# A change to a kernel

A Trainium2 kernel in Tile for eight cores. Each change is traced through the code before it is run; then its result is given, and at the end why.

## The inputs

From the reference program:

~~~python
D_MODEL = 1024
BATCH = 1
SEQ = 128
DEPTH = 1
DEC_BATCH = 1
DEC_SEQ = 512
PAST_LEN = 128
GRID_W = 64
N_FOUR_GROUPS = 4
FOUR_GROUP = 128
FOUR_W = N_FOUR_GROUPS * FOUR_GROUP
N_HEADS = 4
HEAD_K = 128
HEAD_V = 128
HGRN_K_W = N_HEADS * HEAD_K
HGRN_V_W = N_HEADS * HEAD_V
D_FF = 2816
CHUNK = 32
N_MOD = 9
EPS = 1e-6
IN_COLS = FOUR_W + 3 * HGRN_K_W + 2 * HGRN_V_W + 2 * D_MODEL
kernel_name = "hybrid_fnet_hgrn2_macaron_diffusion_step"
_drawn_inputs = setup_float32
def setup_float32(seed: int = 0) -> dict:
    key = jax.random.key(0)
    ks = jax.random.split(key, 17)
    n = jax.random.normal
    f32 = jnp.float32
    return {
        "x_prompt": n(ks[0], (BATCH, SEQ, D_MODEL), f32),
        "x_sample": n(ks[1], (DEC_BATCH, DEC_SEQ, D_MODEL), f32),
        "state_hgrn": 0.5 * n(ks[2], (DEC_BATCH, DEPTH, 2, N_HEADS, HEAD_K, HEAD_V), f32),
        "c": n(ks[3], (DEC_BATCH, D_MODEL), f32),
        "c_ctx": n(ks[4], (D_MODEL,), f32),
        "w_mod": 0.5 * D_MODEL ** -0.5 * n(ks[5], (DEPTH, D_MODEL, N_MOD * D_MODEL), f32),
        "b_mod": 0.01 * n(ks[6], (DEPTH, N_MOD * D_MODEL), f32),
        "norm_pre": 1.0 + 0.05 * n(ks[7], (DEPTH, 3, D_MODEL), f32),
        "norm_post": 1.0 + 0.05 * n(ks[8], (DEPTH, 3, D_MODEL), f32),
        "ffn_w_in": D_MODEL ** -0.5 * n(ks[9], (DEPTH, 2, D_MODEL, 2 * D_FF), f32),
        "ffn_w_out": D_FF ** -0.5 * n(ks[10], (DEPTH, 2, D_FF, D_MODEL), f32),
        "w_in": D_MODEL ** -0.5 * n(ks[11], (DEPTH, D_MODEL, IN_COLS), f32),
        "w_four": FOUR_W ** -0.5 * n(ks[12], (DEPTH, FOUR_W, D_MODEL), f32),
        "hgrn_gain": 1.0 + 0.05 * n(ks[13], (DEPTH, HGRN_V_W), f32),
        "w_hgrn": HGRN_V_W ** -0.5 * n(ks[14], (DEPTH, HGRN_V_W, D_MODEL), f32),
        "w_out": D_MODEL ** -0.5 * n(ks[15], (DEPTH, D_MODEL, D_MODEL), f32),
        "lb_logits": 0.5 * n(ks[16], (DEPTH + 1, 2, HGRN_K_W), f32),
    }
def setup_float32(seed=0):
    import zlib
    import numpy as np
    out = dict(_drawn_inputs(seed))
    spreads = {}
    factors = {'state_hgrn': 8.0, 'norm_post': 3.451, 'hgrn_gain': 6.248}
    for name, (base, spread) in spreads.items():
        noise = np.random.default_rng([zlib.crc32(name.encode()), seed]).standard_normal(out[name].shape)
        drawn = base * np.exp(spread * noise) if base else spread * noise
        out[name] = __import__('jax').numpy.asarray(drawn.astype(out[name].dtype))
    for name, factor in factors.items():
        out[name] = (out[name] * factor).astype(out[name].dtype)
    return out
def setup_inputs():
    return {k: jnp.asarray(v).astype(jnp.bfloat16) for k, v in setup_float32(0).items()}
~~~

## The kernel

This version passes the check below. Parts that the changes do not touch are left out, as marked.

~~~python
import numpy as np
import concourse.bass as bass
from concourse import mybir
AF = mybir.ActivationFunctionType
ALU = mybir.AluOpType
BF = mybir.dt.bfloat16
F32 = mybir.dt.float32
I32 = mybir.dt.int32
GROUPS = [list(range(8))]
D = 1024
KT = 8
FF = 352
HT = [(0, 128), (128, 128), (256, 96)]
EPS = 1e-6
LEVELS = (64, 32, 16)
SHARE = {
    "W1": "W0", "hT30": "hT10", "hT31": "hT11", "ttok0": "hT10", "ttok1": "hT11", "wo2": "wmB", "wh": "wlg",
    "rcv0_01": "rcv0", "rcv1_01": "rcv1", "rcv0_11": "rcv2", "rcv1_11": "rcv3",
    "rcv0_02": "rcv0", "rcv1_02": "rcv1", "rcv0_12": "rcv2", "rcv1_12": "rcv3", "ya0": "wmB", "ya1": "W0",
    "th": "x00", "lf": "x01", "cc_": "x10", "ct": "x11", "dg0": "x02", "dg1": "x12", "gsnd": "snd0",
    "Dl0": "junk", "Dl1": "junk2", "Dl2": "xo", "ma0": "G1", "mb0": "A2", "ma1": "B2", "sall": "wq", "yr": "k2", "orc": "kf",
    "wmA": "am", "yo0": "xo", "yo1": "wz", "b30x": "b10x", "b31x": "b11x", "osnd": "Eq", "ysnd": "uT",
}
BLK = (0, 1, 3, 4)
def input_shard_spec():
    allax = ("core_a", "core_b", "hbm")
    return {
        "ffn_w_out": (None, None, allax, None),
        "state_hgrn": (None, None, "hbm", ("core_a", "core_b"), None, None),
        "lb_logits": (None, "hbm", ("core_a", "core_b")),
    }
def _tables():
    w = np.arange(512)
    r, c = w // 64, w % 64
    th = 2 * np.pi * ((np.outer(r, r) % 8) / 8.0 + (np.outer(c, c) % 64) / 64.0)
    cl, sl = np.cos(th) / 16, np.sin(th) / 16
    n = np.arange(128)
    thp = 2 * np.pi * (np.outer(n, n) % 128) / 128.0
# ... lines 39 to 42 left out
    for h in range(2):
        half = slice(64 * h, 64 * h + 64)
        ch[h, :, 64 * h:64 * h + 64] = cp[:, half] / 16
        ch[h, :, 128 + 64 * h:192 + 64 * h] = -sp[:, half] / 16
    masks = np.zeros((2, 128, 4, 128))
    s, t = np.meshgrid(np.arange(128), np.arange(128), indexing="ij")
    for li, L in enumerate(LEVELS):
# ... lines 50 to 59 left out
BLK = (0, 1, 3, 4)
class Plan:
    def __init__(self):
        self.ev, self.tasks, self.pe, self.dve, self.n = {}, [], 0.0, 0.0, 0
        self.fill = None
    def spawn(self, gen, bias=0.0, at=0.0):
        self.n += 1
        t = {"g": gen, "ready": at, "bias": bias, "n": self.n, "want": None}
        self.tasks.append(t)
        self._next(t)
    def _next(self, t):
        try:
            w = next(t["g"])
            t["want"] = w if isinstance(w, str) else tuple(w) + (0, 0, 0, True)[len(w):]
        except StopIteration:
            self.tasks.remove(t)
    def done(self, name, lat=0.0):
        self.ev[name] = self.now + lat
    def run(self):
        while self.tasks:
# ... lines 80 to 100 left out
            else:
# ... lines 102 to 107 left out
                if dve:
                    self.dve = max(self.dve, end + (0.2 if pe else 0) if wait else st) + dve
                    if wait:
                        end = max(end, self.dve)
# ... lines 112 to 114 left out
def kernel(tc, ins, outs):
    with tc.manual_schedule():
        _kernel(tc, ins, outs)
def _kernel(tc, ins, outs):
# ... lines 119 to 122 left out
    d_tok = nc.inline_tensor(bf(tok), "t_tok")
# ... lines 124 to 131 left out
    V, A_, P_, T_ = nc.vector, nc.scalar, nc.gpsimd, nc.tensor
    plan = Plan()
# ... lines 134 to 136 left out
    with pool as sb, psb as pb, psd as pd:
        cnt = [0]
        def S(shape, dt=BF, name=None, tag=None, bufs=None):
            cnt[0] += 1
            nm = name or f"t{cnt[0]}"
            kw = {}
            if bufs is not None:
                kw["bufs"] = bufs
            return sb.tile(shape, dt, name=nm, tag=tag or SHARE.get(nm, nm), **kw)
        def big(dt=F32):
            cnt[0] += 1
            return pb.tile([128, 512 if dt == F32 else 1024], dt, name=f"big{cnt[0]}", tag="big")
        def mm(o, l, r, st, sp):
            T_.matmul(o, lhsT=l, rhs=r, start=st, stop=sp)
        def flat(t):
            return t[:].rearrange("p a b -> p (a b)")
        cspecs, copen, K = [], {}, {}
        def coll(name, shapes):
            cspecs.append((name, shapes))
        def cadvance():
            if not cspecs:
                copen.clear()
                return
            name, shapes = cspecs.pop(0)
            tiles = [S(sh, dt, nm) for sh, dt, nm in shapes]
            cm = tc.collective(replica_groups=GROUPS, shared_outs=[t[:] for t in tiles], sems=len(tiles))
            cc = cm.__enter__()
            copen.update(name=name, cm=cm, cc=cc, tiles=tiles, i=0)
        def csend(name, src, pat, gather):
            assert copen["name"] == name, (copen["name"], name)
            i, cc, tl = copen["i"], copen["cc"], copen["tiles"]
            kw = {"repeat" if gather else "rearrange": pat}
            inc = cc.remote_dma_broadcast_einops(tl[i][:], src, remote_sem=cc.sems[i], **kw)
            cc.wait_inc(cc.sems[i], inc, acquire=[tl[i][:]])
            copen["i"] += 1
            if copen["i"] == len(tl):
                copen["cm"].__exit__(None, None, None)
                cadvance()
            return tl[i]
        coll("mA", [([128, 8, 4], F32, "mAe")])
        for b in range(2):
            coll(f"f1{b}", [([128, 8, 4, 40], BF, f"rcv{i}_{b}1") for i in range(2)])
            if b == 0:
                coll("mB", [([128, 8, 14], F32, "mBe")])
        for b in range(2):
            coll(f"h2{b}", [([128, 8, KT, 40], BF, f"hT2{b}")])
        coll("gab", [([128, 8, 2, 80], BF, "grc")])
        coll("y", [([128, 8, 80], BF, "yr")])
        coll("o", [([128, 8, 80], BF, "orc")])
        for b in range(2):
            coll(f"h3{b}", [([128, 8, KT, 40], BF, f"hT3{b}")])
        for b in range(2):
            coll(f"f2{b}", [([128, 8, 4, 40], BF, f"rcv{i}_{b}2") for i in range(2)])
            if b == 0:
                coll("kv", [([128, 8, 128], BF, "sall")])
        for b in range(2):
            coll(f"out{b}", [([40, 8, D], BF, f"ya{b}")])
        cadvance()
        onesd = S([128, 128], BF, "onesd")
        V.memset(onesd[:], 0.5 / D)
        warm = pd.tile([128, 512], F32, name="warm", tag="warm")
        def fill(n):
            for _ in range(n):
                mm(warm[:, 0:128], onesd[:], onesd[:], True, True)
        plan.fill = fill
        ld = nc.sync.dma_start
# ... lines 203 to 226 left out
        def load_ffn(i, split, mid=lambda: None):
            src = ins["ffn_w_in"][0, i].rearrange("(k p) c -> p k c", p=128)
            W = K.pop("W2t") if i else S([128, 2 * KT * FF + 3 * D], BF, f"W{i}")
# ... lines 230 to 233 left out
            def inp(j):
                ld(wg[:, n * j:n * j + n, :], src[:, n * j:n * j + n, bass.ds(pid * FF, FF)])
                ld(wu[:, n * j:n * j + n, :], src[:, n * j:n * j + n, bass.ds(pid * FF + 2816, FF)])
            inp(0)
            def rest():
                for j in range(1, split):
                    inp(j)
                mid()
                ld(wo[:, 0:2, :], ins["ffn_w_out"][0, i, 0:256, :].rearrange("(t p) c -> p t c", p=128))
                ld(wo[0:96, 2, :], ins["ffn_w_out"][0, i, 256:352, :])
            return (wg, wu, wo), rest
        def mid():
            for t in range(3):
                ld(xs[1, t][0][:], xs[1, t][1])
        W1, w1rest = load_ffn(0, 2, mid)
        def gate(t):
            P_.memset(t[0:1, 0, 0:1], 0.0)
        onesh = S([128, 128], BF, "onesh")
# ... lines 252 to 272 left out
        def newton(u, n, nm, rows=128):
            y, a, h = (S([rows, n], F32, nm + c) for c in "yah")
            V.tensor_scalar(y[:].bitcast(I32), u.bitcast(I32), -0.5, float(0x5F3759DF - 0x400000), ALU.mult, ALU.add)
            V.tensor_tensor(a[:], y[:], y[:], op=ALU.mult)
            V.tensor_tensor(a[:], a[:], u, op=ALU.mult)
            V.scalar_tensor_tensor(out=h[:], in0=a[:], scalar=1.5, in1=a[:], op0=ALU.subtract, op1=ALU.mult)
            V.scalar_tensor_tensor(out=y[:], in0=a[:], scalar=1.5, in1=y[:], op0=ALU.subtract, op1=ALU.mult)
            V.scalar_tensor_tensor(out=h[:], in0=a[:], scalar=1.5, in1=h[:], op0=ALU.subtract, op1=ALU.mult)
            V.scalar_tensor_tensor(out=y[:], in0=h[:], scalar=1.5, in1=y[:], op0=ALU.subtract, op1=ALU.mult)
            return y
# ... lines 283 to 287 left out
        A_.activation(cond[:, :, 0], pB[:, 8:16], AF.Silu)
        def mods(p, w, i):
            for k in range(KT):
                mm(p[:, 2 * i:2 * i + 2], w[:, k, 128 * i:128 * i + 128], cond[:, k, :], k == 0, k == KT - 1)
        def mods_send(p, nt, nm):
            own = S([128, nt * 2], F32, nm + "o")
            V.tensor_copy(own[:], p[:, 0:2 * nt])
            return csend(nm, own[:], "R p f -> S p R f", True)
        def mods2(ev, nt, base, nm):
            md = S([128, 8 * nt, 2], F32, nm + "m")
            V.tensor_tensor(md[:], ev[:].rearrange("p r (i t) -> p (r i) t", t=2),
                            prm[:, base:base + 8 * nt].unsqueeze(2).to_broadcast([128, 8 * nt, 2]), op=ALU.add)
            return md
        junk = S([128, D], BF, "junk")
        junk2 = S([128, D], BF, "junk2")
        def sumsq(b, t):
            x_, n = xs[b, t][0], 128 if t < 2 else 64
            if t == 1:
                V.scalar_tensor_tensor(out=junk2[0:n, :], in0=x_[:], scalar=1.0, in1=x_[:], op0=ALU.mult,
                                       op1=ALU.mult, accum_out=ssb[b][0:n, t:t + 1])
            else:
                A_.activation(junk[0:n, :], x_[:], AF.Square, accum_out=ssb[b][0:n, t:t + 1])
        def scale_x(b):
            u = S([128, 3], F32, f"su{b}")
            V.tensor_scalar(u[:], ssb[b][:], 0.5 / D, 0.5 * EPS, ALU.mult, ALU.add)
            r = newton(u[:], 3, f"rn{b}")
            for t in range(3):
                x_, n = xs[b, t][0], 128 if t < 2 else 64
                V.tensor_scalar(x_[:], x_[:], r[0:n, t:t + 1], None, ALU.mult)
        sumsq(0, 0)
        pmA = big()
        fill(12)
        mods(pmA, wmA, 0)
        mods(pmA, wmA, 1)
        evA = mods_send(pmA, 2, "mA")
        P_.memset(W1[0][0:1, 4, 0:1], 0.0)
        w1rest()
        xo = S([80, D], BF, "xo")
        for b in range(2):
            ld(xo[40 * b:40 * b + 32, :], ins["x_sample"][0, bass.ds(pid * 32 + 256 * b, 32), :])
            ld(xo[40 * b + 32:40 * b + 40, :], ins["x_prompt"][0, bass.ds(pid * 8 + 64 * b, 8), :])
        wmB = S([128, KT, 896], BF, "wmB")
        for j in range(2):
            ld(wmB[:, 4 * j:4 * j + 4, :], wm[:, 4 * j:4 * j + 4, bass.ds(pid * 896 + 2048, 896)])
        dirt = S([128, 5], F32, "dirt")
        ld(dirt[:], d_dir[bass.ds(dr, 1), :, :].rearrange("a p c -> p (a c)"))
        wi = ins["w_in"][0].rearrange("(k p) c -> p k c", p=128)
        wz, wq, wv, wu_ = (S([128, KT, 128], BF, n_) for n_ in ("wz", "wq", "wv", "wu_"))
        wgab = S([128, KT, 256], BF, "wgab")
        maskt = S([128, 4, 128], BF, "maskt")
        st0 = S([128, 128], BF, "st0")
        tch = S([128, 256], BF, "tch")
        ttokp = S([128, 256], BF, "ttokp")
        wlg = S([128, KT, 512], BF, "wlg")
        ttok = [S([128, 2, 1024], BF, f"ttok{i}") for i in range(2)]
        wo2 = S([128, KT, D], BF, "wo2")
        wh = S([128, 4, D], BF, "wh")
        wf = S([128, 4, D], BF, "wf")
        sumsq(0, 1)
        sumsq(0, 2)
        fill(20)
        pA = big(BF)
        T_.transpose(pA[:, 0:126], rowsA[:, :], ident[0:126, 0:126])
        prm = S([128, 126], F32, "prm")
# ... lines 352 to 355 left out
        KORD = ((0, 0), (1, 0), (0, 1), (1, 1), (0, 2), (1, 2), (2, 0), (2, 1))
        def x_transposes(b, ks, pt, t):
            x_, n = xs[b, t][0], 128 if t < 2 else 64
            for j, k in enumerate(ks):
                T_.transpose(pt[:, 320 * j + 128 * t:320 * j + 128 * t + n], x_[:, 128 * k:128 * k + 128], ident[0:n, 0:n])
        def x_evac(b, k, pt, j):
            h = hT1[b]
            for ty, o, i_ in ((1, h[:, k, :, 0:32], pt[:, 320 * j:320 * j + 256].rearrange("p (a b) -> p a b", a=8)),
                              (0, h[:, k, :, 32:40], pt[:, 320 * j + 256:320 * j + 320].rearrange("p (a b) -> p a b", a=8))):
                if k not in K3[1]:
                    V.tensor_scalar(o, i_, a1[:, k, ty:ty + 1], sh1[:, k, ty:ty + 1], ALU.mult, ALU.add)
                else:
                    A_.activation(o, i_, AF.Identity, scale=a1[:, k, ty:ty + 1], bias=sh1[:, k, ty:ty + 1])
        fill(12)
        pts = [big(BF) for _ in K3]
        for t in range(3):
            for ks_, pt in zip(K3, pts):
# ... lines 373 to 375 left out
        def pre_coef(sc, i, nm):
            a = S([128, KT, 2], F32, nm)
            V.scalar_tensor_tensor(out=a[:], in0=sc, scalar=1.0,
                                   in1=prm[:, 72 + 8 * i:80 + 8 * i].unsqueeze(2).to_broadcast([128, KT, 2]),
                                   op0=ALU.add, op1=ALU.mult)
            return a
        a1 = pre_coef(sc1, 0, "a1")
        def h1cols(b):
            return lambda k: hT1[b][:, k, :, :].rearrange("p a b -> p (a b)")
        def ffn_task(nm, b, mv, W, first=None, wait=None):
# ... lines 386 to 389 left out
            def flush():
                while pend:
                    pend.pop(0)()
            def silu(pg, m):
                sg = S([128, 320], BF, tag="sg", bufs=2)
                A_.activation(sg[0:m, :], pg[0:m, 0:320], AF.Silu)
                return sg
            def gate_up(pu, sg, t, m):
                hd = S([128, 320], BF, tag=f"hid{t}", bufs=2)
                V.tensor_tensor(hd[0:m, :], pu[0:m, 0:320], sg[0:m, :], op=ALU.mult)
                hid.append(hd)
            for t, (c0, m) in enumerate(HT):
                if first and t < 2:
                    pg, pu = first[2 * t], first[2 * t + 1]
                    sg = silu(pg, m)
                else:
                    pg, pu = big(), big()
                    for w, p in ((wg, pg), (wu, pu)):
                        yield (1.31, 0, 0.4 if pend else 0, False)
                        flush()
                        for k in range(KT):
                            mm(p[0:m, 0:320], w[:, k, c0:c0 + m], mv(k), k == 0, k == KT - 1)
                        if w is wg:
                            sg = silu(pg, m)
                pend.append(lambda pu=pu, sg=sg, t=t, m=m: gate_up(pu, sg, t, m))
            for i in range(2):
                snd = S([128, 8, 4, 40], BF, tag=f"snd{i}")
                for kk in range(4):
                    k = 4 * i + kk
                    yield (0.49, 0, 0.4 if b == 0 and k % 2 == 1 or k == 0 else 0, False)
                    flush()
                    po = big()
                    for t, (c0, m) in enumerate(HT):
                        mm(po[:, 0:320], wo[0:m, t, 128 * k:128 * k + 128], hid[t][0:m, :], t == 0, t == 2)
                    e = (snd[:, :, kk, :], po[:, 0:320].rearrange("p (a b) -> p a b", a=8))
                    pend.append((lambda e=e: V.tensor_copy(*e)) if b == 0 and k % 2 == 0 else (lambda e=e: A_.copy(*e)))
                yield (0, 0)
                flush()
                if nm == "f2" and b == 0 and i == 0:
                    yield "h3s1"
                rcvs[nm, b, i] = csend(f"{nm}{b}", snd[:], "R p S a f -> S p R a f", False)
                plan.done(f"{nm}{b}{i}", 2.6 if i == 0 else 2.8)
                if b == 1 and i == 1:
                    plan.done(nm + "s")
                if nm == "f1" and b == 0 and i == 1:
                    gate(wz)
                    ld(wz[:], wi[:, :, bass.ds(head * 128 + dr * 512 + 1024, 128)])
                    ld(wq[:], wi[:, :, bass.ds(head * 128 + 512, 128)])
                    ld(wv[:], wi[:, :, bass.ds(head * 128 + 2048, 128)])
                    ld(flat(maskt), d_mask[bass.ds(dr, 1), :, :].rearrange("a p c -> p (a c)"))
                    ld(st0[:], ins["state_hgrn"][0, 0, 0, 0])
        rcvs = {}
        def add_pieces(nm, b, p, i):
            r_ = rcvs[nm, b, i]
            for R in range(8):
                mm(p[:, 0:160], ident[:], r_[:, R, :, :].rearrange("p a f -> p (a f)"), R == 0, R == 7)
        def meansq(sq, n, w, on):
            pn = big()
            mm(pn[:, 0:w], eps1[:], one1[0:1, 0:w], True, False)
            mm(pn[:, 0:w], eps2[:], one1[0:1, 0:w], False, False)
            for k in range(n):
                mm(pn[:, 0:w], on[:], sq[:, k, :] if n > 1 else sq, False, k == n - 1)
            return pn
        def residual(p_fn, parts, x, G, nm, out):
# ... lines 454 to 456 left out
            for i in range(parts):
                p = big()
                yield from p_fn(p, i)
                yield (0, 0, 0.3)
# ... lines 461 to 488 left out
        for n_, (q, j) in enumerate(KORD):
            k = K3[q][j]
            x_evac(0, k, pts[q], j)
            for t in range(2):
                c0, m = HT[t]
                for w, p in zip(W1[:2], accA[2 * t:2 * t + 2]):
                    mm(p[0:m, 0:320], w[:, k, c0:c0 + m], h1cols(0)(k), n_ == 0, n_ == KT - 1)
        xT = S([128, KT, 80], F32, "xT")
        def mod(m):
            return K["mB"][:, 8 * (m - 2):8 * (m - 1), :]
        def expand(c, nm):
            e = S([128, KT, 40], F32, nm)
            P_.tensor_copy(e[:, :, 0:32], c[:, :, 1:2].to_broadcast([128, KT, 32]))
            P_.tensor_copy(e[:, :, 32:40], c[:, :, 0:1].to_broadcast([128, KT, 8]))
            K[nm] = e
        def post_coef(g, i, f, nm):
            a = S([128, KT, 2], F32, nm)
            V.scalar_tensor_tensor(out=a[:], in0=g, scalar=f,
                                   in1=prm[:, 96 + 8 * i:104 + 8 * i].unsqueeze(2).to_broadcast([128, KT, 2]),
                                   op0=ALU.mult, op1=ALU.mult)
            return a
        dd, omd, sgn, nsgn, ndd = (dirt[:, i:i + 1] for i in range(5))
        hgain = S([128, 4], F32, "hgain")
        hl = S([128, 3], F32, "hl")
        for t in range(3):
            sumsq(1, t)
        scale_x(1)
        def second_x_task():
            yield (0, 2.8)
            for n_, ks_ in enumerate(K3):
                yield (0.55, 0)
                pt = big(BF)
                for t in range(3):
                    x_transposes(1, ks_, pt, t)
                yield (0, 0.2, 0 if n_ == 1 else 0.54 * len(ks_), False)
                for j, k in enumerate(ks_):
                    x_evac(1, k, pt, j)
            plan.done("h1B", 1.0)
        def modsB_task():
            yield "f101"
            yield (0, -2.9)
            p = big()
            for i in range(7):
                yield (0.2, 0)
                mods(p, wmB, i)
            ev = mods_send(p, 7, "mB")
            yield (0.35, 0)
            px = big(BF)
            for k in range(KT):
                T_.transpose(px[:, 80 * k:80 * k + 80], xo[:, 128 * k:128 * k + 128], ident[0:80, 0:80])
            V.tensor_copy(flat(xT), px[:, 0:640])
            V.tensor_scalar(hgain[:], prm[:, 120:124], 0.5, None, ALU.mult)
            lbd = S([128, 1], F32, "lbd")
            V.tensor_tensor(lbd[:], prm[:, 124:125], prm[:, 125:126], op=ALU.subtract)
            A_.activation(lbd[:], lbd[:], AF.Tanh, scale=0.5)
            V.tensor_scalar(hl[:, 0:1], lbd[:], -0.25, 0.25, ALU.mult, ALU.add)
            V.tensor_scalar(hl[:, 1:2], lbd[:], 0.25, 0.75, ALU.mult, ALU.add)
            V.tensor_scalar(hl[:, 2:3], lbd[:], 0.25, -0.25, ALU.mult, ALU.add)
            yield (0, 1.5)
            K["mB"] = mods2(ev, 7, 16, "mB")
            expand(post_coef(mod(2), 0, 0.5, "g1c"), "G1")
            expand(pre_coef(mod(4), 1, "a2c"), "A2")
            expand(mod(3), "B2")
            plan.done("mB", 1.5)
            yield (0, 4.0)
            expand(post_coef(mod(5), 1, 1.0, "g2c"), "G2")
            expand(pre_coef(mod(7), 2, "a3c"), "A3")
            yield (0, 4.0)
            expand(mod(6), "B3")
            expand(post_coef(mod(8), 2, 0.5, "g3c"), "G3")
        x1, h2, hT2 = [None, None], [None, None], [None, None]
        def pieces_fn(nm, b):
            def f(p, i):
                yield f"{nm}{b}{i}"
                yield (0.65, 0.2)
                add_pieces(nm, b, p, i)
            return f
        def bound1(b):
            o = [None]
            yield f"f1{b}1"
            yield "mB"
            yield from residual(pieces_fn("f1", b), 2, xT[:, :, 40 * b:40 * b + 40], K["G1"], f"b1{b}", o)
            x1[b] = o[0]
            yield from prenorm(x1[b], K["A2"], K["B2"], f"b1{b}p", o)
            h2[b] = o[0]
            if b == 0:
                yield "f1s"
            yield (0, 0)
            hT2[b] = csend(f"h2{b}", h2[b][:], "R p a f -> S p R a f", True)
            plan.done(f"h2{b}", 3.0)
            yield (0, 0.2)
            if b == 0:
                gate(wu_)
                ld(wu_[:], wi[:, :, bass.ds(head * 128, 128)])
                ld(wgab[:], wi[:, :, bass.ds(pid * 256 + 3072, 256)])
                ld(tch[:], d_ch[bass.ds(dr, 1), :, :].rearrange("a p c -> p (a c)"))
                ld(ttokp[:], d_tokp[:, :])
                ld(wlg[:], wi[:, :, 2560:3072])
            else:
                gate(ttok[0])
                for i in range(2):
                    ld(ttok[i][:], d_tok[256 * i:256 * i + 256, :].rearrange("(t p) c -> p t c", p=128))
                ld(wf[:], ins["w_four"][0].rearrange("(k p) c -> p k c", p=128))
                ld(wh[:], ins["w_hgrn"][0].rearrange("(k p) c -> p k c", p=128))
                for i in range(4):
                    ld(wo2[:, 2 * i:2 * i + 2, :], ins["w_out"][0].rearrange("(k p) c -> p k c", p=128)[:, 2 * i:2 * i + 2, :])
        th = S([128, 640], F32, "th")
        lf = S([128, 640], F32, "lf")
        qs = S([128, 640], BF, "qs")
        tq = S([128, 640], BF, "tq")
        ks = S([128, 640], BF, "ks")
        vT = S([128, 640], BF, "vT")
        uT = S([128, 640], BF, "uT")
        cc_ = S([128, 640], F32, "cc_")
        ct = S([128, 640], F32, "ct")
        vv = S([128, 640], BF, "vv")
        gsnd = S([128, 8, 2, 80], BF, "gsnd")
        def proj(w, b):
            p = big()
            h = hT2[b]
            s0, p0 = (0, 256) if b == 0 else (64, 0)
            for k in range(KT):
                mm(p[:, s0:s0 + 256], w[:, k, :], h[:, :, k, 0:32], k == 0, k == KT - 1)
            for k in range(KT):
                mm(p[:, p0:p0 + 64], w[:, k, :], h[:, :, k, 32:40], k == 0, k == KT - 1)
            return p
        def inproj_task(b):
            yield f"h2{b}"
            c = slice(320 * b, 320 * b + 320)
            yield (1.35, 0)
            p = proj(wz, b)
            A_.activation(th[:, c], p[:, 0:320], AF.Tanh, scale=0.5)
            P_.tensor_scalar(ks[:, c], th[:, c], hl[:, 2:3], hl[:, 0:1], ALU.mult, ALU.add)
            if b == 1:
                A_.activation(lf[:, c], th[:, c], AF.Ln, scale=hl[:, 0:1], bias=hl[:, 1:2])
                plan.done(f"lf{b}", 1.9)
            yield (1.35, 0)
            p = proj(wq, b)
            A_.activation(tq[:, c], p[:, 0:320], AF.Tanh, scale=0.5)
            if b == 0:
                A_.activation(lf[:, c], th[:, c], AF.Ln, scale=hl[:, 0:1], bias=hl[:, 1:2])
            if b == 0:
                plan.done(f"lf{b}", 1.9)
            yield (0, 0.5 if b == 0 else 1.0)
            yield (0, 0, 0.4, False)
            V.scalar_tensor_tensor(out=qs[:, c], in0=tq[:, c], scalar=1.0, in1=p[:, 0:320], op0=ALU.add, op1=ALU.mult)
            yield (1.35, 0)
            p = proj(wv, b)
            A_.copy(vT[:, c], p[:, 0:320])
            plan.done(f"v{b}", 0.5)
        def extra_task(b):
            yield f"v{b}"
            c = slice(320 * b, 320 * b + 320)
            yield (1.35, 0)
            p = proj(wu_, b)
            A_.copy(uT[:, c], p[:, 0:320])
            plan.done(f"u{b}", 0.5)
            for i in range(2):
                yield (1.25, 0)
                p = big()
                for k in range(KT):
                    mm(p[:, 0:320], wgab[:, k, 128 * i:128 * i + 128], hT2[b][:, :, k, :], k == 0, k == KT - 1)
                tg = S([128, 320], F32, tag="tgab", bufs=2)
                A_.activation(tg[:], p[:, 0:320], AF.Tanh, scale=0.5)
                P_.tensor_scalar(gsnd[:, :, i, 40 * b:40 * b + 40], tg[:].rearrange("p (a b) -> p a b", a=8), 0.5, 0.5, ALU.mult, ALU.add)
            if b == 1:
                yield (0, 1.0)
                K["grc"] = csend("gab", gsnd[:], "R p S a f -> S p R a f", False)
                plan.done("gab", 2.5)
        def blk(t, b, lo=0, hi=640):
            return t[:, lo:hi].rearrange("p (n b) -> p n b", b=b)
        dce = S([128, 5], F32, "dce")
        dcm = S([128, 5], F32, "dcm")
        Eq = S([128, 640], BF, "Eq")
        Ek = S([128, 640], BF, "Ek")
        q2 = S([128, 640], BF, "q2")
        k2 = S([128, 640], BF, "k2")
        kf = S([128, 640], BF, "kf")
        kb = S([128, 640], BF, "kb")
        Aa = S([128, 4, 640], BF, "am")
        dec = S([128, 5], F32, "dec")
        GR = ((0, 256), (256, 640))
        def hgrn_task(g):
            lo, hi = GR[g]
            w = hi - lo
            nb = w // 128
            b0 = lo // 128
            c = slice(lo, hi)
            def bk(t, b):
                return t[:, 0:w].rearrange("p (n b) -> p n b", b=b)
            f = w / 256
            yield f"lf{g}"
            yield (0, 0.1, 1.0 * f)
            V.tensor_tensor_scan(cc_[:, c], amask[:, c], lf[:, c], 0.0, ALU.mult, ALU.add)
            V.scalar_tensor_tensor(out=ct[:, c], in0=lf[:, c], scalar=ndd, in1=cc_[:, c], op0=ALU.mult, op1=ALU.add)
            Dl, El = [None] * 4, [None] * 4
            def level_sub(li):
                Dl[li] = S([128, 384], F32, tag=SHARE.get(f"Dl{li}", f"Dl{li}"))
                if li < 3:
                    L = LEVELS[li]
                    ref = blk(cc_, 2 * L, lo, hi)[:, :, L - 1:L].to_broadcast([128, w // (2 * L), 2 * L])
                    eng = P_ if li < 2 else V
                    eng.tensor_tensor(bk(Dl[li], 2 * L), blk(ct, 2 * L, lo, hi), ref, op=ALU.subtract)
                else:
                    ref = blk(cc_, 16, lo, hi)[:, :, 7:8].to_broadcast([128, w // 16, 16])
                    V.tensor_tensor(bk(Dl[li], 16), blk(ct, 16, lo, hi), ref, op=ALU.subtract)
                    V.tensor_scalar(Dl[li][:, 0:w], Dl[li][:, 0:w], 40.0, -40.0, ALU.min, ALU.max)
            def level_exp(li):
                E = S([128, 384], BF, tag="El", bufs=2)
                E2 = E
                if li < 3:
                    L = LEVELS[li]
                    A_.activation(bk(E, 2 * L)[:, :, 0:L], bk(Dl[li], 2 * L)[:, :, 0:L], AF.Exp, scale=-1.0)
                    A_.activation(bk(E, 2 * L)[:, :, L:], bk(Dl[li], 2 * L)[:, :, L:], AF.Exp)
                else:
                    A_.activation(E[:, 0:w], Dl[li][:, 0:w], AF.Exp, scale=sgn)
                    E2 = S([128, 384], BF, "El2")
                    A_.activation(E2[:, 0:w], Dl[li][:, 0:w], AF.Exp, scale=nsgn)
                El[li] = (E, E2)
            def level_mul(li):
                E, E2 = El[li]
                X = S([128, 384], BF, tag="Xl", bufs=2)
                Y = S([128, 384], BF, tag="Yl", bufs=2)
                V.tensor_tensor(X[:, 0:w], qs[:, c], E[:, 0:w], op=ALU.mult)
                V.tensor_tensor(Y[:, 0:w], ks[:, c], E2[:, 0:w], op=ALU.mult)
                return X, Y
            def level_mm(li, X, Y):
                pa = big()
                for n in range(nb):
                    mm(pa[:, 128 * n:128 * n + 128], Y[:, 128 * n:128 * n + 128], X[:, 128 * n:128 * n + 128], True, True)
                return pa
            def level_mask(li, pa):
                V.tensor_tensor(blk(Aa[:, li, :], 128, lo, hi), pa[:, 0:w].rearrange("p (n b) -> p n b", b=128),
                                maskt[:, li:li + 1, :].to_broadcast([128, nb, 128]), op=ALU.mult)
            level_sub(0)
            level_sub(1)
            yield (0, 0, 0.15)
            V.tensor_scalar(dce[:, b0:b0 + nb], blk(cc_, 128, lo, hi)[:, :, 127], dd, None, ALU.mult)
            V.tensor_scalar(dcm[:, b0:b0 + nb], blk(cc_, 128, lo, hi)[:, :, 127], omd, None, ALU.mult)
            for n in range(b0, b0 + nb):
                cb = slice(128 * n, 128 * n + 128)
                A_.activation(Ek[:, cb], ct[:, cb], AF.Exp, scale=nsgn, bias=dcm[:, n:n + 1])
                A_.activation(Eq[:, cb], ct[:, cb], AF.Exp, scale=sgn, bias=dce[:, n:n + 1])
            A_.activation(dec[:, b0:b0 + nb], blk(cc_, 128, lo, hi)[:, :, 127], AF.Exp)
            yield (0, 0, 0.34 * f, False)
            level_sub(2)
            yield f"v{g}"
            yield (0.2, 0)
            pvt = big(BF)
            for n in range(nb):
                T_.transpose(pvt[:, 128 * n:128 * n + 128], vT[:, lo + 128 * n:lo + 128 * n + 128], ident[:])
            yield (0, 0, 0.6 * f)
            level_sub(3)
            yield (0, 0.1, 0.42 * f)
            V.tensor_tensor(k2[:, c], ks[:, c], Ek[:, c], op=ALU.mult)
            V.tensor_tensor(q2[:, c], qs[:, c], Eq[:, c], op=ALU.mult)
            level_exp(0)
            A_.copy(vv[:, c], pvt[:, 0:w])
            yield (0.2, 0.1)
            pk = big(BF)
            for n in range(nb):
                T_.transpose(pk[:, 128 * n:128 * n + 128], k2[:, lo + 128 * n:lo + 128 * n + 128], ident[:])
            level_exp(1)
            A_.activation(kf[:, c], pk[:, 0:w], AF.Copy, scale=omd)
            A_.activation(kb[:, c], pk[:, 0:w], AF.Copy, scale=dd)
            if g == 1:
                V.tensor_copy(kf[:, 256:384], pk[:, 0:128])
            plan.done(f"kf{g}", 0.9)
            yield (0, 0.1, 0.42 * f)
            xy = level_mul(0)
# ... lines 759 to 770 left out
            level_mask(3, pa)
            plan.done(f"lv{g}", 0.2)
        def cols(t, n):
            return t[:, 128 * BLK[n]:128 * BLK[n] + 128]
        gg = {}
        def g_task(b):
            yield "v1"
            yield (0.9, 0)
            p = big()
            for i in range(4):
                for k in range(KT):
                    mm(p[:, 40 * i:40 * i + 40], wlg[:, k, 128 * i:128 * i + 128], h2[b][:, k, :], k == 0, k == KT - 1)
            g_ = S([128, 160], F32, f"gg{b}")
            tg = S([128, 160], F32, f"tg{b}")
            A_.activation(tg[:], p[:, 0:160], AF.Tanh, scale=0.5)
            yield (0, 0.4)
            V.scalar_tensor_tensor(out=g_[:], in0=tg[:], scalar=1.0, in1=p[:, 0:160], op0=ALU.add, op1=ALU.mult)
            P_.tensor_tensor(g_[:].rearrange("p (a b) -> p a b", a=4), g_[:].rearrange("p (a b) -> p a b", a=4),
                             hgain[:].unsqueeze(2).to_broadcast([128, 4, 40]), op=ALU.mult)
            gg[b] = g_
        def state_task():
            yield "kf0"
            yield "kf1"
            yield (0.5, 0)
            pkv = big()
            for j in range(3):
                mm(pkv[:, 128 * j:128 * j + 128], cols(kf, j), cols(vv, j), True, False)
                mm(pkv[:, 128 * j:128 * j + 128], cols(kb, 3 - j), cols(vv, 3 - j), False, True)
            mm(pkv[:, 384:512], kf[:, 256:384], vv[:, 256:384], True, True)
            yield (0, 0.1, 0.4)
            dA = S([128, 5], F32, "dA")
            dB = S([128, 5], F32, "dB")
            V.tensor_scalar(dA[:], dec[:], omd, None, ALU.mult)
            V.tensor_scalar(dB[:], dec[:], dd, None, ALU.mult)
            for j in range(3):
                V.tensor_tensor(dA[:, BLK[j]:BLK[j] + 1], dA[:, BLK[j]:BLK[j] + 1], dB[:, BLK[3 - j]:BLK[3 - j] + 1], op=ALU.add)
            SA = S([128, 4, 128], BF, "SA")
            SB = S([128, 4, 128], BF, "SB")
# ... lines 809 to 822 left out
        def kv_task():
            yield "f201"
            yield (0, -2.0)
            sall = csend("kv", K["sfin"][:], "R p f -> S p R f", True)
            plan.done("kvs", 0.0)
            yield (0, 3.0)
            for d_ in range(2):
                ld(outs[2][0, 0, d_].rearrange("h k v -> k h v"), sall[:, d_::2, :])
        def o_task():
# ... lines 832 to 853 left out
            yield (0, 0.3)
            K["orc"] = csend("o", osnd[:].rearrange("p s b f -> p s (b f)"), "R p S f -> S p R f", False)
            K["W2t"] = S([128, 2 * KT * FF + 3 * D], BF, "W1")
            P_.memset(K["W2t"][0:1, 0:1], 0.0)
            K["W2"], w2rest = load_ffn(1, 2)
            w2rest()
            plan.done("o", 2.0)
        def four_task():
            yield "u0"
            yield "u1"
            PQ = S([128, 5, 256], BF, "PQ")
            for n0, n1 in ((0, 2), (2, 4), (4, 5)):
                yield (0.25, 0)
                pp = big()
                for n in range(n0, n1):
                    mm(pp[:, 256 * (n - n0):256 * (n - n0) + 256], uT[:, 128 * n:128 * n + 128], tch[:], True, True)
                A_.copy(PQ[:, n0:n1, :].rearrange("p a b -> p (a b)"), pp[:, 0:256 * (n1 - n0)])
            yield (0, 1.5)
            py, pyp = big(), big()
            yield (1.0, 0)
            for n in range(4):
                q_ = PQ[:, BLK[n], :]
                mm(py[:, 0:512], q_[:, 0:128], ttok[n // 2][:, n % 2, 0:512], n == 0, False)
                mm(py[:, 0:512], q_[:, 128:256], ttok[n // 2][:, n % 2, 512:1024], False, n == 3)
                if n == 1:
                    yield (1.2, 0)
            mm(pyp[:, 0:128], PQ[:, 2, 0:128], ttokp[:, 0:128], True, False)
            mm(pyp[:, 0:128], PQ[:, 2, 128:256], ttokp[:, 128:256], False, True)
            yield (0, 0)
            ysnd = S([128, 8, 2, 40], BF, "ysnd")
            A_.copy(ysnd[:, :, :, 0:32].rearrange("p s b f -> p b s f"), py[:, 0:512].rearrange("p (b s f) -> p b s f", b=2, s=8))
            A_.copy(ysnd[:, :, :, 32:40].rearrange("p s b f -> p b s f"), pyp[:, 0:128].rearrange("p (b s f) -> p b s f", b=2, s=8))
            yield "gab"
            yield (0, -2.0)
            K["yr"] = csend("y", ysnd[:].rearrange("p s b f -> p s (b f)"), "R p S f -> S p R f", False)
            plan.done("ys", 0.0)
            yield (0, 2.0)
            plan.done("y", 0)
        x2, hT3 = [None, None], [None, None]
        ma = {}
        def fl(ap):
            return ap.rearrange("p r i f -> p (r i) f")
        def v40(p):
            return p[:, 0:320].rearrange("p (a b) -> p a b", b=40)
        def brancha_task(b):
            yield "y"
            yield "gab"
            p = big()
            for k in range(KT):
                if k % 2 == 0:
# ... lines 904 to 960 left out
            def p_fn(p, i):
                yield (0.85, 0.2)
                for kk in range(4):
                    k = 4 * i + kk
                    for r in range(KT):
                        mm(p[:, 40 * kk:40 * kk + 40], wo2[:, r, 128 * k:128 * k + 128], mg_[:, r, :], r == 0, r == KT - 1)
# ... lines 967 to 976 left out
        def ffn2_task(b):
            yield f"h3{b}"
            yield from ffn_task("f2", b, lambda k: hT3[b][:, :, k, :], K["W2"])
# ... lines 980 to 999 left out
        plan.spawn(second_x_task(), bias=1.4)
        plan.spawn(modsB_task(), bias=0.2)
        plan.spawn(bound1(0), bias=0.5)
        plan.spawn(ffn_task("f1", 1, h1cols(1), W1, wait="h1B"), bias=0.2)
        plan.spawn(bound1(1), bias=1.2)
        plan.spawn(inproj_task(0), bias=0.1)
        plan.spawn(hgrn_task(0), bias=0.7)
        plan.spawn(inproj_task(1), bias=0.5)
        plan.spawn(hgrn_task(1), bias=0.6)
        plan.spawn(state_task(), bias=0.4)
# ... lines 1010 to 1013 left out
        plan.spawn(four_task(), bias=0.1)
        plan.spawn(kv_task())
        plan.spawn(o_task(), bias=0.5)
        for b in range(2):
            plan.spawn(brancha_task(b))
        plan.spawn(front_task(), bias=0.6)
# ... lines 1020 to 1027 left out
~~~

## The check

Each version is built for the chip and then run in the instruction-level simulator with its race detector on. The run must end, and the outputs must be finite and agree with the reference within bounds. A version can fail by a data race, a semaphore race, a deadlock, NaN or inf, wrong values, a read of memory that it has not written, or a refusal by the build. The simulator fills memory that was never written with NaN and refuses most reads of bytes that still belong to an earlier tile. Tile gives a tile its slot at its first write; tiles of one tag take their slots in the order in which the code first writes them, while other ready work may be reordered; a deadlock over slots is found when the kernel is built. The race detector takes semaphore waits and drains, with what follows from them, as order. Queue order serves between TensorE's matmuls and transposes, except in the row-tile case below; on another engine it does not order a compute instruction's write after an earlier compute instruction's read, whatever the distance. It also counts as data races, when nothing orders them, two engines on one PSUM bank and 32-partition quadrant, reads included; two matmuls from different row tiles of one tiling mode into one bank and quadrant; and two Pool instructions in which different Q7 cores both read or both write the same 16 partitions, the cores being counted from each operand's start partition. A wait on an engine's compute instruction covers its earlier compute instructions. Most reads of SBUF or PSUM bytes last written under another tensor's name are refused, padding included.

## Change 1, to the kernel above

~~~diff
--- before.py
+++ after.py
@@ -14,10 +14,10 @@
 EPS = 1e-6
 LEVELS = (64, 32, 16)
 SHARE = {
-    "W1": "W0", "hT30": "hT10", "hT31": "hT11", "ttok0": "hT10", "ttok1": "hT11", "wo2": "wmB", "wh": "wlg",
+    "W1": "W0", "hT30": "hT10", "hT31": "hT11", "Wm": "W0", "wo2": "wmB",
     "rcv0_01": "rcv0", "rcv1_01": "rcv1", "rcv0_11": "rcv2", "rcv1_11": "rcv3",
     "rcv0_02": "rcv0", "rcv1_02": "rcv1", "rcv0_12": "rcv2", "rcv1_12": "rcv3", "ya0": "wmB", "ya1": "W0",
-    "th": "x00", "lf": "x01", "cc_": "x10", "ct": "x11", "dg0": "x02", "dg1": "x12", "gsnd": "snd0",
+    "th": "x00", "lf": "x01", "cc_": "x10", "ct": "x11", "dg0": "x02", "dg1": "x12", "gsnd": "snd0", "eq": "hT10", "ek": "hT11",
     "Dl0": "junk", "Dl1": "junk2", "Dl2": "xo", "ma0": "G1", "mb0": "A2", "ma1": "B2", "sall": "wq", "yr": "k2", "orc": "kf",
     "wmA": "am", "yo0": "xo", "yo1": "wz", "b30x": "b10x", "b31x": "b11x", "osnd": "Eq", "ysnd": "uT",
 }
@@ -174,10 +174,9 @@
                 cadvance()
             return tl[i]
         coll("mA", [([128, 8, 4], F32, "mAe")])
+        coll("mB", [([128, 8, 14], F32, "mBe")])
         for b in range(2):
             coll(f"f1{b}", [([128, 8, 4, 40], BF, f"rcv{i}_{b}1") for i in range(2)])
-            if b == 0:
-                coll("mB", [([128, 8, 14], F32, "mBe")])
         for b in range(2):
             coll(f"h2{b}", [([128, 8, KT, 40], BF, f"hT2{b}")])
         coll("gab", [([128, 8, 2, 80], BF, "grc")])
@@ -338,8 +337,6 @@
         st0 = S([128, 128], BF, "st0")
         tch = S([128, 256], BF, "tch")
         ttokp = S([128, 256], BF, "ttokp")
-        wlg = S([128, KT, 512], BF, "wlg")
-        ttok = [S([128, 2, 1024], BF, f"ttok{i}") for i in range(2)]
         wo2 = S([128, KT, D], BF, "wo2")
         wh = S([128, 4, D], BF, "wh")
         wf = S([128, 4, D], BF, "wf")
@@ -427,6 +424,8 @@
                 flush()
                 if nm == "f2" and b == 0 and i == 0:
                     yield "h3s1"
+                if nm == "f1" and b == 0 and i == 0:
+                    yield "mBs"
                 rcvs[nm, b, i] = csend(f"{nm}{b}", snd[:], "R p S a f -> S p R a f", False)
                 plan.done(f"{nm}{b}{i}", 2.6 if i == 0 else 2.8)
                 if b == 1 and i == 1:
@@ -520,18 +519,22 @@
                 pt = big(BF)
                 for t in range(3):
                     x_transposes(1, ks_, pt, t)
-                yield (0, 0.2, 0 if n_ == 1 else 0.54 * len(ks_), False)
+                yield (0, 0.1)
                 for j, k in enumerate(ks_):
+                    yield (0, 0, 0 if n_ == 1 else 0.54, False)
                     x_evac(1, k, pt, j)
             plan.done("h1B", 1.0)
         def modsB_task():
+            yield (0, 4.6)
+            p = big()
+            yield (1.0, 0.1)
+            for i in range(7):
+                mods(p, wmB, i)
+            yield (0, 0, 0.1)
+            ev = mods_send(p, 7, "mB")
+            plan.done("mBs")
             yield "f101"
             yield (0, -2.9)
-            p = big()
-            for i in range(7):
-                yield (0.2, 0)
-                mods(p, wmB, i)
-            ev = mods_send(p, 7, "mB")
             yield (0.35, 0)
             px = big(BF)
             for k in range(KT):
@@ -544,7 +547,7 @@
             V.tensor_scalar(hl[:, 0:1], lbd[:], -0.25, 0.25, ALU.mult, ALU.add)
             V.tensor_scalar(hl[:, 1:2], lbd[:], 0.25, 0.75, ALU.mult, ALU.add)
             V.tensor_scalar(hl[:, 2:3], lbd[:], 0.25, -0.25, ALU.mult, ALU.add)
-            yield (0, 1.5)
+            yield (0, 0.3)
             K["mB"] = mods2(ev, 7, 16, "mB")
             expand(post_coef(mod(2), 0, 0.5, "g1c"), "G1")
             expand(pre_coef(mod(4), 1, "a2c"), "A2")
@@ -579,15 +582,18 @@
             yield (0, 0.2)
             if b == 0:
                 gate(wu_)
+                Wm = S([128, 2 * KT * FF + 3 * D], BF, "Wm")
+                K["wlg"] = Wm[:, 0:4096].rearrange("p (k c) -> p k c", k=KT)
+                K["ttok"] = [Wm[:, 4096 + 2048 * i:6144 + 2048 * i].rearrange("p (t c) -> p t c", t=2) for i in range(2)]
                 ld(wu_[:], wi[:, :, bass.ds(head * 128, 128)])
                 ld(wgab[:], wi[:, :, bass.ds(pid * 256 + 3072, 256)])
                 ld(tch[:], d_ch[bass.ds(dr, 1), :, :].rearrange("a p c -> p (a c)"))
                 ld(ttokp[:], d_tokp[:, :])
-                ld(wlg[:], wi[:, :, 2560:3072])
             else:
-                gate(ttok[0])
+                gate(K["wlg"])
+                ld(K["wlg"], wi[:, :, 2560:3072])
                 for i in range(2):
-                    ld(ttok[i][:], d_tok[256 * i:256 * i + 256, :].rearrange("(t p) c -> p t c", p=128))
+                    ld(K["ttok"][i], d_tok[256 * i:256 * i + 256, :].rearrange("(t p) c -> p t c", p=128))
                 ld(wf[:], ins["w_four"][0].rearrange("(k p) c -> p k c", p=128))
                 ld(wh[:], ins["w_hgrn"][0].rearrange("(k p) c -> p k c", p=128))
                 for i in range(4):
@@ -612,13 +618,18 @@
             for k in range(KT):
                 mm(p[:, p0:p0 + 64], w[:, k, :], h[:, :, k, 32:40], k == 0, k == KT - 1)
             return p
+        def qs_task(b, p):
+            yield (0, 0.4 if b == 0 else 0.4)
+            yield (0, 0, 0.4, False)
+            c = slice(320 * b, 320 * b + 320)
+            V.scalar_tensor_tensor(out=qs[:, c], in0=tq[:, c], scalar=1.0, in1=p[:, 0:320], op0=ALU.add, op1=ALU.mult)
         def inproj_task(b):
             yield f"h2{b}"
             c = slice(320 * b, 320 * b + 320)
             yield (1.35, 0)
             p = proj(wz, b)
             A_.activation(th[:, c], p[:, 0:320], AF.Tanh, scale=0.5)
-            P_.tensor_scalar(ks[:, c], th[:, c], hl[:, 2:3], hl[:, 0:1], ALU.mult, ALU.add)
+            (V if b == 0 else P_).tensor_scalar(ks[:, c], th[:, c], hl[:, 2:3], hl[:, 0:1], ALU.mult, ALU.add)
             if b == 1:
                 A_.activation(lf[:, c], th[:, c], AF.Ln, scale=hl[:, 0:1], bias=hl[:, 1:2])
                 plan.done(f"lf{b}", 1.9)
@@ -627,17 +638,15 @@
             A_.activation(tq[:, c], p[:, 0:320], AF.Tanh, scale=0.5)
             if b == 0:
                 A_.activation(lf[:, c], th[:, c], AF.Ln, scale=hl[:, 0:1], bias=hl[:, 1:2])
-            if b == 0:
                 plan.done(f"lf{b}", 1.9)
-            yield (0, 0.5 if b == 0 else 1.0)
-            yield (0, 0, 0.4, False)
-            V.scalar_tensor_tensor(out=qs[:, c], in0=tq[:, c], scalar=1.0, in1=p[:, 0:320], op0=ALU.add, op1=ALU.mult)
+            plan.spawn(qs_task(b, p), at=plan.now)
             yield (1.35, 0)
             p = proj(wv, b)
             A_.copy(vT[:, c], p[:, 0:320])
             plan.done(f"v{b}", 0.5)
+            plan.done(f"vp{b}")
         def extra_task(b):
-            yield f"v{b}"
+            yield f"vp{b}"
             c = slice(320 * b, 320 * b + 320)
             yield (1.35, 0)
             p = proj(wu_, b)
@@ -666,6 +675,8 @@
         kf = S([128, 640], BF, "kf")
         kb = S([128, 640], BF, "kb")
         Aa = S([128, 4, 640], BF, "am")
+        eq = S([128, 640], F32, "eq")
+        ek = S([128, 640], F32, "ek")
         dec = S([128, 5], F32, "dec")
         GR = ((0, 256), (256, 640))
         def hgrn_task(g):
@@ -687,7 +698,7 @@
                 if li < 3:
                     L = LEVELS[li]
                     ref = blk(cc_, 2 * L, lo, hi)[:, :, L - 1:L].to_broadcast([128, w // (2 * L), 2 * L])
-                    eng = P_ if li < 2 else V
+                    eng = P_ if li < 2 and g == 1 else V
                     eng.tensor_tensor(bk(Dl[li], 2 * L), blk(ct, 2 * L, lo, hi), ref, op=ALU.subtract)
                 else:
                     ref = blk(cc_, 16, lo, hi)[:, :, 7:8].to_broadcast([128, w // 16, 16])
@@ -722,14 +733,17 @@
                                 maskt[:, li:li + 1, :].to_broadcast([128, nb, 128]), op=ALU.mult)
             level_sub(0)
             level_sub(1)
-            yield (0, 0, 0.15)
-            V.tensor_scalar(dce[:, b0:b0 + nb], blk(cc_, 128, lo, hi)[:, :, 127], dd, None, ALU.mult)
-            V.tensor_scalar(dcm[:, b0:b0 + nb], blk(cc_, 128, lo, hi)[:, :, 127], omd, None, ALU.mult)
-            for n in range(b0, b0 + nb):
-                cb = slice(128 * n, 128 * n + 128)
-                A_.activation(Ek[:, cb], ct[:, cb], AF.Exp, scale=nsgn, bias=dcm[:, n:n + 1])
-                A_.activation(Eq[:, cb], ct[:, cb], AF.Exp, scale=sgn, bias=dce[:, n:n + 1])
-            A_.activation(dec[:, b0:b0 + nb], blk(cc_, 128, lo, hi)[:, :, 127], AF.Exp)
+            yield (0, 0, 0.9 * f)
+            nbb = lambda t: blk(t, 128, lo, hi)
+            V.tensor_scalar(dce[:, b0:b0 + nb], nbb(cc_)[:, :, 127], dd, None, ALU.mult)
+            V.tensor_scalar(dcm[:, b0:b0 + nb], nbb(cc_)[:, :, 127], omd, None, ALU.mult)
+            V.scalar_tensor_tensor(out=nbb(eq), in0=nbb(ct), scalar=sgn,
+                                   in1=dce[:, b0:b0 + nb].unsqueeze(2).to_broadcast([128, nb, 128]), op0=ALU.mult, op1=ALU.add)
+            V.scalar_tensor_tensor(out=nbb(ek), in0=nbb(ct), scalar=nsgn,
+                                   in1=dcm[:, b0:b0 + nb].unsqueeze(2).to_broadcast([128, nb, 128]), op0=ALU.mult, op1=ALU.add)
+            A_.activation(dec[:, b0:b0 + nb], nbb(cc_)[:, :, 127], AF.Exp)
+            A_.activation(Ek[:, c], ek[:, c], AF.Exp)
+            A_.activation(Eq[:, c], eq[:, c], AF.Exp)
             yield (0, 0, 0.34 * f, False)
             level_sub(2)
             yield f"v{g}"
@@ -779,7 +793,7 @@
             p = big()
             for i in range(4):
                 for k in range(KT):
-                    mm(p[:, 40 * i:40 * i + 40], wlg[:, k, 128 * i:128 * i + 128], h2[b][:, k, :], k == 0, k == KT - 1)
+                    mm(p[:, 40 * i:40 * i + 40], K["wlg"][:, k, 128 * i:128 * i + 128], h2[b][:, k, :], k == 0, k == KT - 1)
             g_ = S([128, 160], F32, f"gg{b}")
             tg = S([128, 160], F32, f"tg{b}")
             A_.activation(tg[:], p[:, 0:160], AF.Tanh, scale=0.5)
@@ -873,8 +887,8 @@
             yield (1.0, 0)
             for n in range(4):
                 q_ = PQ[:, BLK[n], :]
-                mm(py[:, 0:512], q_[:, 0:128], ttok[n // 2][:, n % 2, 0:512], n == 0, False)
-                mm(py[:, 0:512], q_[:, 128:256], ttok[n // 2][:, n % 2, 512:1024], False, n == 3)
+                mm(py[:, 0:512], q_[:, 0:128], K["ttok"][n // 2][:, n % 2, 0:512], n == 0, False)
+                mm(py[:, 0:512], q_[:, 128:256], K["ttok"][n // 2][:, n % 2, 512:1024], False, n == 3)
                 if n == 1:
                     yield (1.2, 0)
             mm(pyp[:, 0:128], PQ[:, 2, 0:128], ttokp[:, 0:128], True, False)
~~~

### Trace

1. Hunks in order.
   - SHARE: `ttok0`, `ttok1` and `wh` lose their shares. `Wm` joins tag W0, `eq` joins hT10, `ek` joins hT11.
   - Collectives: `mB` opens right after `mA`, before `f10`.
   - The `wlg` and `ttok` tiles are dropped.
   - `ffn_task`: `yield "mBs"` before the first f1 send.
   - `second_x_task`: a yield before each evacuation.
   - `modsB_task`: matmuls and send move to the front.
   - `bound1`: `Wm` is created at b=0 and loaded at b=1.
   - `qs_task` is split out and spawned; ks for b=0 goes to Vector; extra waits on `vp`.
   - hgrn: `eq`/`ek` F32 [128,640]; group 0 subtracts on Vector; the per-block Exps become one each.
   - `g_task` and `four_task` read the views in K.

2. Space. W0 holds 2·8·352+3·1024 = 8704 bf16 = 17408 bytes, and Wm has the same shape. Tag wlg (8192 bytes) goes; `wh` has its own 4·1024·2 = 8192. An hT1 slot needs 5120 bytes for hT30 and eq takes 2560. The sum does not grow.

3. Wm views. `Wm[:, 0:4096]` with k=8 gives 8×512, matching `wi[:, :, 2560:3072]`. ttok 0 covers 4096..6144 and ttok 1 covers 6144..8192, each 2×1024, matching 256 rows of d_tok as (t p) c. The end, 8192, is inside 8704. `gate` indexes `t[0:1, 0, 0:1]`, valid for the 3-D view.

4. Who releases W0 before Wm? The first write of Wm is the Pool memset in `gate(K["wlg"])` in bound1(1), after `csend("h21")`. That task starts with `yield "f111"`, and that event is set after the second f1 send of b=1, hence after every gate, up and wo matmul of both halves is emitted. The memset waits on PE work already queued, so no cycle. Do the ttok loads, which miss the memset's bytes, escape the wait? The wlg load overlaps the memset's element and waits for it; the ttok loads follow on the same sync sequencer, which performs that wait before it issues them. Closed by `ld(K["wlg"], ...)` standing first.

5. Who writes wlg and ttok before the first read? `g_task` yields "v1", which needs hT21, hence bound1(1)'s send. The loads stand after one more `yield (0, 0.2)`, whereas v1 needs three projections of 1.35 and the 3.0 latency of h21. `four_task` waits for u1, later still. The K entries are set in bound1(0), whose h20 send precedes h21 by the assert in csend. Closed.

6. The next tenant of W0 is W2t in `o_task`, by `P_.memset(K["W2t"][0:1, 0:1])`. Could Pool block on Wm readers that PE reaches only after Pool? The memset follows `csend("o")`, which the assert puts after `csend("y")`, which follows the ttok matmuls. The wlg matmuls wait only for v1, and then ask for (0.9, 0); their spawn lines are left out. Even when emitted later, their own operands need only h2, the wlg load and a PSUM bank. No cycle is visible.

7. eq and ek. eq's first write is Vector's in hgrn_task(0), behind lf0, behind h20. `bound1(0)` yields "f1s" before that send, so all f1 matmuls that read hT10 and hT11 are emitted. hT30 and hT31 open after "o"; both Exp reads precede o by data. Groups write columns 0..256 and 256..640, and ACT reads exactly the group's columns, so no unwritten byte is read.

8. Values and legality. Before: exp(ct·nsgn + dcm) and exp(ct·sgn + dce). Now Vector forms the same sums in fp32 and ACT takes Exp. For g=0, nb=2, shape [128,2,128]; for g=1, nb=3, b0=2. `dce[:, b0:b0 + nb].unsqueeze(2).to_broadcast` is a step-0 SBUF read; scalars are [128,1]. Every operand starts at partition 0, so the Trainium skill's warning on VectorE inputs in different quadrants does not apply. dce and dcm are written by the two lines above, and Tile supplies the wait.

9. mB order. After mA, cadvance opens mB; `f10` may open only after mB's csend. `yield "mBs"` precedes the first f1 csend of b=0, and `plan.done("mBs")` follows the mB send, so the assert holds. Is there a plan cycle? modsB's front waits only for time 4.6, not for an event. `yield "f101"` now follows the send, so f1 waits on mBs and modsB's rest on f1: acyclic. f11 still follows f10.

10. mB data. The matmuls read wmB and cond, both issued before the tasks; wmB's loads depend on no later work. The seven column pairs of p are closed groups in sequence, so clearing the bank's bits leaves finished data, as the Trainium skill's PSUM page states: bits are cleared, not bytes. mBe has its own tag. A peer's mB may come before this core has consumed mA, but it lands in another tile under that collective's own `cc.sems`; f11 could likewise follow mB unconsumed.

11. second_x: `pt` stays live over up to three evacuations of 0.54. Could seven later banks be demanded first? The number of buffers and `run` are partly left out. Evacuations are requested with False and f1 banks cost 0.49 to 1.31 of PE, so about 1.6 admits some four. No cycle is shown.

12. qs. Removed: the guarantee that qs is emitted before `v{b}` is done. Could hgrn's `V.tensor_tensor(q2[:, c], qs[:, c], ...)` be emitted before qs's write, and so read unwritten bytes? qs_task is ready 0.4 after wq's step, and its 0.4 of Vector has wait False. For b=0, hgrn(0) wakes at lf0 (+1.9), then has five Vector steps, a v0 wait and a transpose before q2. For b=1, lf1 is due 1.9 after wz while wq ends 1.35 later; the scan (1.5), the eq and ek step (1.35) and v1, a further 1.35 projection plus 0.5, all precede q2. The margin is microseconds, though the choosing lines of `run` are left out.

13. qs_task's bank p. It is held 0.4 plus Vector time while PE does at most one or two projections. `c` is set before the read. `spawn` calls next on a new generator, not the one running, and `at=plan.now` uses the field that `done` uses. Tanh's write of tq is emitted before the spawn.

14. ks for b=0 on Vector and Dl on Vector for g=0: fp32 SBUF inputs, dependencies by tile. Dl0's slot (junk, 2048 bytes) takes 1536; the earlier Squares are long emitted. `vp` is set with v, only without latency.

15. Weighing: nothing certain is found. The riskiest new access is q2's read of qs after the lost order, closed by `yield f"v{g}"` and the steps before it, all later than qs_task's 0.4. A small risk remains in hidden scheduling lines. The forecast is a pass.

Verdict before the run: it passes the check (chance of passing: 77 in 100).

### Result

The version read memory that it had not written, or went out of bounds.

~~~text
concourse.bass_interp.WorkerFailure: Worker process crashed during simulation: 1 (exit code 1), 2 (exit code 1), 3 (exit code 1), 4 (exit code 1), 5 (exit code 1), 6 (exit code 1), 7 (exit code 1), 8 (exit code 1)
Worker 1 raised RuntimeError: Attempt to read data for sbuf tensor qs_420 (id: 66) accessed memory that's uninitialized
(The other workers' errors are in this exception's `raised`, and on stderr.)
~~~

## Trying a fix

The message says that worker 1 read unwritten bytes of sbuf tensor `qs_420`; it names neither the reader nor the columns. The change moved the only write of `qs` out of `inproj_task`, where it preceded `plan.done(f"v{b}", 0.5)`, into `qs_task`, set off by `plan.spawn(qs_task(b, p), at=plan.now)`, which announces nothing. `hgrn_task` still waits only for lf and v before `q2` and `level_mul` read `qs`. Step 12 trusted times, but the spawned task has bias 0.0 against 0.7 and 0.6, so the planner likely emitted a read first. A repair can supply an event after the write. Group 1 reads columns 256 to 640, which both halves write (0 to 320, 320 to 640), so it needs both. Waiting beside v restores the lost order and leaves the projections free.

~~~diff
--- before.py
+++ after.py
@@ -624,4 +624,5 @@
             c = slice(320 * b, 320 * b + 320)
             V.scalar_tensor_tensor(out=qs[:, c], in0=tq[:, c], scalar=1.0, in1=p[:, 0:320], op0=ALU.add, op1=ALU.mult)
+            plan.done(f"qs{b}")
         def inproj_task(b):
             yield f"h2{b}"
@@ -748,4 +749,6 @@
             level_sub(2)
             yield f"v{g}"
+            for b_ in range(g + 1):
+                yield f"qs{b_}"
             yield (0.2, 0)
             pvt = big(BF)
~~~

Every printed read of `qs` in `hgrn_task` now comes after the emission of its writes, whatever the planner chooses. `qs_task` waits for no event, so the event graph gains no cycle, and no memory is added. The remaining risks are the PSUM bank `p`, which may be held until a late `qs_task` while other projections ask for banks, and a second fault hidden behind this early crash, such as an order around `Wm` or `eq`. A pass is more likely than not. Chance of passing: 77 in 100.

The patched version passed the check.

The pass confirms that a missing event order let the read come first; the patched version was not run on a chip. The patch cures this and keeps `qs_task` split out. It orders a little more than the fault needs: the `pvt` transposes and `level_sub(3)` now wait, though they read no `qs`; just before the `k2` and `q2` lines would do. The bias explanation is a guess at left-out lines.

## Why change 1 failed

The rule comes from the code. Under `tc.manual_schedule()` a task's instructions are emitted when the plan resumes it, and between two tasks already spawned a named event is what the printed code offers to fix their order. A read emitted before the write of the same tile has no write to wait for. Before the change, the `qs` write stood ahead of the event that `yield f"v{g}"` awaits.

A chip would be harmed too (not run): the product would use whatever bytes the slot held, since in program order the write comes later.

The trace in hindsight. Step 12 went wrong. It quoted the right read and asked the right question, then closed it with "The margin is microseconds", and step 15 repeated that `yield f"v{g}"` closes it. It assumed that ready at 0.4 means emitted at 0.4.

The figures in a `yield` are requests to the plan, so a sum of those figures proves no emission order. The check that was missing is a search for an event: in the failing version `qs_task` contains no `plan.done`, and nothing printed that `hgrn_task` waits for is set by the task that writes `qs`.

Step 5 closed in the same way: it sets a `yield (0, 0.2)` against three projections and a latency of 3.0, yet neither `v1` nor `u1` is set by the code that emits the `wlg` and `ttok` loads, and the h20 send comes before the yield after which the K entries are set. Its "Closed" is unproved too, though the patched version passed with those lines as they were.

Steps 11 and 13 bound the holds on banks `pt` and `p` by the same kind of estimate, so they are equally unproved; the passing run reports no fault there.

To carry over. When a write moves out of a task into a spawned one, list each reader that relied on the old task's events. Before each such read require a wait for an event set after the write, directly or through a chain of events, or another order that the code fixes.
